# A change to a kernel

A Trainium2 kernel in raw Bass. Each change is traced through the code before it is run; then its result is given, and at the end why.

## The inputs

From the reference program:

~~~python
D_MODEL = 2048
BATCH = 1
SEQ = 256
DEPTH = 2
DIFF_HEADS = 8
DIFF_QK_DIM = 64
DIFF_V_DIM = 128
DIFF_WIDTH = DIFF_HEADS * DIFF_V_DIM
MLA_HEADS = 8
MLA_Q_RANK = 512
MLA_KV_RANK = 512
MLA_NOPE_DIM = 128
MLA_ROPE_DIM = 64
MLA_V_DIM = 128
MLA_WIDTH = MLA_HEADS * MLA_V_DIM
MIX_WIDTH = DIFF_WIDTH + MLA_WIDTH
IN_SIZES = (
    DIFF_HEADS * 2 * DIFF_QK_DIM,
    DIFF_HEADS * 2 * DIFF_QK_DIM,
    DIFF_WIDTH,
    DIFF_WIDTH,
    MLA_Q_RANK,
    MLA_KV_RANK,
    MLA_ROPE_DIM,
    MLA_WIDTH,
)
IN_WIDTH = sum(IN_SIZES)
ROPE_THETA = 10000.0
NUM_BUCKETS = 32
MAX_DISTANCE = 128
BLOCK_Q = 128
EPS = 1e-6
NEG_INF = -1e30
DEPTH_2 = 1
SSM_HEAD_DIM = 64
SSM_HEADS = D_MODEL // SSM_HEAD_DIM
D_SSM = SSM_HEADS * SSM_HEAD_DIM
SSM_GROUPS = 8
HEADS_PER_GROUP = SSM_HEADS // SSM_GROUPS
D_STATE = 128
CONV_WIDTH = 4
SSD_CHUNK = 128
D_XBC = D_SSM + 2 * SSM_GROUPS * D_STATE
ATT_HEAD_DIM = 128
ATT_HEADS = D_MODEL // ATT_HEAD_DIM
D_ATT = ATT_HEADS * ATT_HEAD_DIM
def setup_inputs(seed=0):
    out = dict(first_inputs(seed))
    for name, value in second_inputs(seed + 1).items():
        if name != "x":
            out[name + "_2"] = value
    return out
def setup_inputs(seed=0):
    import zlib
    import numpy as np
    out = dict(_drawn_inputs(seed))
    spreads = {}
    factors = {'diff_subln_g': 5.012, 'mla_q_norm_g': 8.0, 'mla_kv_norm_g': 8.0, 'conv_b_2': 5.491}
    for name, (base, spread) in spreads.items():
        noise = np.random.default_rng([zlib.crc32(name.encode()), seed]).standard_normal(out[name].shape)
        drawn = base * np.exp(spread * noise) if base else spread * noise
        out[name] = __import__('jax').numpy.asarray(drawn.astype(out[name].dtype))
    for name, factor in factors.items():
        out[name] = (out[name] * factor).astype(out[name].dtype)
    return out
~~~

## The kernel

This version passes the check below. Parts that the changes do not touch are left out, as marked.

~~~python
import math
from contextlib import ExitStack, contextmanager
import concourse.bass as bass
from concourse import mybir
F32 = mybir.dt.float32
F32R = mybir.dt.float32r
ALU = mybir.AluOpType
ACT = mybir.ActivationFunctionType
ET = mybir.EngineType
AX = mybir.AxisListType
P = 128
D = 2048
S = 256
T = S // P
DEPTH = 2
UNIT = 512
KC = 2
CHUNK = KC * UNIT
RING = 4
KT = D // P
UC = KT // KC
EPS = 1e-6
NEG = -1e30
CREDIT = 512
DH, DQK, DV = 8, 64, 128
MH, NOPE, ROPE, MV = 8, 128, 64, 128
# ... lines 27 to 35 left out
GT = UNIT // P
GROUPS = FF // UNIT
GROUP2_CHUNKS = 2 * (UC + D // UNIT * (GT // KC))
C_G, C_QG, C_KVG, C_SUB, C_LAM, C_INIT = 0, 16, 20, 24, 152, 408
C_N = 410
B_PRE, B_MLP, B_SSM, B_CW, B_CB, B_DTB, B_AL, B_DS = 0, 16, 32, 48, 176, 208, 240, 272
B_N = 304
class Mark:
    def __init__(self, sem, n, frames):
        self.sem, self.n, self.frames = sem, n, frames
class Marks:
    def __init__(self, nc, plan):
        self.nc, self.plan, self.stack = nc, plan, []
        self.count, self.named = {}, {}
        self.eng = {"pe": nc.tensor, "act": nc.scalar, "dve": nc.vector, "pool": nc.gpsimd,
                    "sp": nc.sync}
        self.handle = {}
    def add(self, name, handle, start=0):
        self.handle[name], self.count[name] = handle, start
    def stride(self, frame, sem):
        return self.plan.get((frame, sem), 0)
    @contextmanager
    def loop(self, name, n, carry=()):
# ... lines 59 to 72 left out
        for k, m in frame["marks"].items():
            self.plan[(name, "last", k)] = (m.sem, m.n)
    def done(self, ins, sem, name=None, by=1):
        ins.then_inc(self.handle[sem], by)
        self.count[sem] += by
        return self.keep(name, Mark(sem, self.count[sem], list(self.stack)))
    def keep(self, name, m):
        if name:
            self.named[name] = m
            for f in self.stack:
                f["marks"][name] = m
        return m
    def value(self, sem, n, frames, back=None):
        v = n
        for f in frames:
            st = self.stride(f["name"], sem)
            if f["live"]:
                k = f["var"]
                v = v + (k * st if st else 0)
                if f is back:
                    assert not self.plan.get("real") or n - st > 0, (sem, n, st)
# ... lines 94 to 97 left out
    def wait_value(self, eng, sem, v, alone=True):
        self.eng[eng].wait_ge(self.handle[sem], v)
        if alone and not isinstance(v, int):
            self.eng[eng].sem_inc(self.handle["holder_" + eng])
    def wait(self, eng, m):
        if m is not None:
            self.wait_value(eng, m.sem, self.value(m.sem, m.n, m.frames))
    def wait_last(self, eng, name):
        if not self.stack:
            return self.wait(eng, self.named.get(name))
# ... lines 108 to 110 left out
        last = self.plan.get((f["name"], "last", name))
        if last is None:
            return self.wait(eng, self.named.get(name))
        sem, n = last
        self.wait_value(eng, sem, self.value(sem, n, list(self.stack), back=f))
def build(nc, plan, x, layer_c, w_in, w_uq, w_ukv, w_out, rel_table, block_c, rows_c, w_in_2,
          w_out_2, w_up, w_down, c_ident, c_tri, c_mask, c_bucket, c_rope, out):
    with ExitStack() as ctx:
        def sb(name, shape, dt=F32):
            return ctx.enter_context(nc.sbuf_tensor(name, shape, dt))
        def sem(name):
            return ctx.enter_context(nc.semaphore(name))
        M = Marks(nc, plan)
        pe, act, dve, pool, sp = nc.tensor, nc.scalar, nc.vector, nc.gpsimd, nc.sync
        wait, done, last, keep = M.wait, M.done, M.wait_last, M.keep
# ... lines 126 to 128 left out
        a_hi = sb("a_hi", [P, KT, S], F32R)
        a_lo = sb("a_lo", [P, KT, S], F32R)
        b_hi = sb("b_hi", [P, 2 * GT, S], F32R)
        b_lo = sb("b_lo", [P, 2 * GT, S], F32R)
        xres = sb("xres", [P, T, D])
        ident = sb("ident", [P, P])
# ... lines 135 to 139 left out
        bc = sb("bc", [P, B_N])
        ARENA = 21 * 1024
        arena = sb("arena", [P, ARENA])
        stat = sb("stat", [P, 128])
        def cut(at, *shape):
            n = 1
            for v in shape:
                n *= v
            assert at + n <= ARENA, (at, n)
            ap = arena[:, at:at + n]
            if len(shape) == 2:
                return ap.rearrange("p (a b) -> p a b", b=shape[1])
            if len(shape) == 3:
                return ap.rearrange("p (a b c) -> p a b c", b=shape[1], c=shape[2])
            return ap
        pg = ctx.enter_context(nc.psum_tensor("pg", [P, 2, 2, 512], F32))
        pa = ctx.enter_context(nc.psum_tensor("pa", [P, 4, 512], F32))
        bias_dram = nc.dram_tensor("bias_scratch", (P, DH, 512), F32, kind="Internal").ap()
        for e in ("pe", "act", "dve", "pool"):
            M.add(e, sem(f"progress_{e}"), CREDIT)
            M.eng[e].sem_inc(M.handle[e], CREDIT)
        for e in ("pe", "act", "dve", "pool", "sp"):
            M.handle["holder_" + e] = sem(f"holder_{e}")
        landed = [sem(f"landed{s}") for s in range(RING)]
        M.add("rounded", sem("rounded"))
        M.add("split", sem("split"), RING)
        dve.sem_inc(M.handle["split"], RING)
        M.add("used", sem("used"))
        M.count["unit"] = 0
        M.add("out_a", sem("out_a"), 2)
        M.add("out_v", sem("out_v"), 2)
        act.sem_inc(M.handle["out_a"], 2)
        dve.sem_inc(M.handle["out_v"], 2)
# ... lines 173 to 178 stand in the diff
        def stream():
            c = [0]
            def load(src, n, k, base):
                s = c[0] % RING
                num = base + c[0]
                M.wait_value("sp", "split", num + 1)
                dst = raw[:, s, 0:k * n].rearrange("p (k n) -> p k n", k=k)
                sp.dma_start(dst, src.rearrange("(k p) n -> p k n", p=P)).then_inc(landed[s], 32)
                c[0] += 1
            def units(w, col, n, base, chunks=UC):
# ... lines 189 to 195 left out
            with sp.Fori(0, DEPTH) as l:
                lb = l * LAYER_CHUNKS
                win = w_in[bass.ds(l * D, D), :]
# ... lines 199 to 236 left out
            def down(g, base):
                c0 = c[0]
                with sp.Fori(0, D // UNIT // 2) as u:
                    for j in range(RING):
                        e, k = j // (GT // KC), j % (GT // KC)
                        load(w_down[bass.ds(g + k * KC * P, KC * P),
                                    bass.ds(u * (2 * UNIT) + e * UNIT, UNIT)], UNIT, KC, base + u * RING)
                c[0] = c0 + D // UNIT * (GT // KC)
# ... lines 245 to 265 left out
        def split_next():
            s = M.count["rounded"] % RING
            M.count[f"landed{s}"] += 32
            M.wait_value("act", f"landed{s}", here(f"landed{s}"), alone=False)
            if chunk_no[0]:
                M.wait_value("act", "used", here("used"), alone=False)
            done(act.copy(w_hi[:, s, :], raw[:, s, :]), "rounded")
            M.wait_value("dve", "rounded", here("rounded"), alone=False)
# ... lines 274 to 276 left out
        def host(steps):
            hosted["at"], hosted["steps"] = 0, steps
            for f in steps.get(-1, ()):
                f()
        def multiply(emit):
            s = M.count["used"] % RING
            M.wait_value("pe", "split", here("used") + RING + 1, alone=False)
# ... lines 284 to 289 left out
        def column_chunk(s, k0, par, first, final, a0):
            ins = None
            for kk in range(KC):
                for f in range(4):
# ... lines 294 to 297 left out
                    for n, (l, r) in enumerate(((wh, ah), (wh, al), (wl, ah))):
                        ins = pe.matmul(o, l, r, start=(first and kk == 0 and f % 2 == 0 and n == 0),
# ... lines 300 to 302 left out
        def narrow_chunk(s, k0, par, first, final, n, kc):
            ins = None
            for kk in range(kc):
                wh, wl = w_hi[:, s, kk * n:(kk + 1) * n], w_lo[:, s, kk * n:(kk + 1) * n]
                ah, al = a_hi[:, k0 + kk, :], a_lo[:, k0 + kk, :]
                for m, (l, r) in enumerate(((wh, ah), (wh, al), (wl, ah))):
                    ins = pe.matmul(pg[0:n, par, 0, 0:S], l, r, start=(first and kk == 0 and m == 0),
                                    stop=(final and kk == kc - 1 and m == 2))
            return ins
        def row_chunk(s, k0, par, first, final, a0, act_hi=None, act_lo=None, n=UNIT, kc=KC):
            ins = None
            for kk in range(kc):
                wh, wl = w_hi[:, s, kk * n:(kk + 1) * n], w_lo[:, s, kk * n:(kk + 1) * n]
                for t in range(T):
                    ah = (act_hi or a_hi)[:, a0 + k0 + kk, t * P:(t + 1) * P]
                    al = (act_lo or a_lo)[:, a0 + k0 + kk, t * P:(t + 1) * P]
                    for m, (l, r) in enumerate(((ah, wh), (ah, wl), (al, wh))):
                        ins = pe.matmul(pg[:, par, t, 0:n], l, r,
# ... lines 321 to 323 left out
        def unit(kind, evac, chunks=UC, a0=0, n=UNIT, kc=KC, hi=None, lo=None, after=None):
            par = M.count["unit"] % 2
            M.wait_value("pe", "out_a", here("unit") + 1)
            M.wait_value("pe", "out_v", here("unit") + 1)
# ... lines 328 to 354 left out
        def fence(engines=("pe", "act", "dve", "pool"), on=("pe", "act", "dve", "pool"), gemm=True):
            for e in engines:
                for o in on + (("used", "out_a", "out_v") if gemm else ()):
                    M.wait_value(e, o, here(o))
        def rstd(ss, dst, width):
            n = ss.shape[1]
            m = done(dve.tensor_scalar(ss, ss, 1.0 / width, EPS, ALU.mult, ALU.add), "dve")
            wait("pool", m)
            return done(pool.tensor_tensor(dst, ss, cvals[:, 1:2].to_broadcast([P, n]), ALU.pow), "pool")
        def transposer(src, a0, gain=None, diag=None, banks=(0, 1, 2, 3), free=None):
            def turn(kp):
                b = banks[kp % len(banks)]
                last("pe", f"bank{b}")
                for kk in range(2):
                    for t in range(T):
                        k = 2 * kp + kk
                        o = pa[:, b, kk * S + t * P:kk * S + (t + 1) * P]
                        if diag is None:
                            ins = pe.transpose(o, src(t)[:, k * P:(k + 1) * P], ident[:, :])
                        else:
                            ins = pe.matmul(o, src(t)[:, k * P:(k + 1) * P], diag(t), start=True,
                                            stop=True)
                m = done(ins, "pe")
                wait("act", m)
                wait("dve", m)
                if free:
                    free(kp)
                if gain is None:
                    dst_h = a_hi[:, a0 + 2 * kp:a0 + 2 * kp + 2, :]
                    dst_l = a_lo[:, a0 + 2 * kp:a0 + 2 * kp + 2, :]
                    ps = pa[:, b, :].rearrange("p (k s) -> p k s", k=2)
                    h = done(act.copy(dst_h, ps), "act")
                    wait("dve", h)
                    return done(dve.tensor_tensor(dst_l, ps, dst_h.bitcast(F32), ALU.subtract), "dve",
                                f"bank{b}")
                for kk in range(2):
                    k = 2 * kp + kk
                    h = done(act.activation(a_hi[:, a0 + k, :], pa[:, b, kk * S:(kk + 1) * S], ACT.Copy,
                                            scale=gain[:, k:k + 1]), "act")
                wait("dve", h)
                for kk in range(2):
                    k = 2 * kp + kk
                    m = done(dve.scalar_tensor_tensor(a_lo[:, a0 + k, :], pa[:, b, kk * S:(kk + 1) * S],
                                                      gain[:, k:k + 1], a_hi[:, a0 + k, :].bitcast(F32),
                                                      ALU.mult, ALU.subtract), "dve", f"bank{b}")
                return m
            return turn
        def feed(turn, n, ahead=3):
            marks = {}
            def bring(kp):
                marks[kp] = turn(kp)
            steps = {k: [] for k in range(-1, n)}
            for kp in range(n):
                steps[max(kp - ahead, -1)].append(lambda kp=kp: bring(kp))
            for kp in range(n):
                steps[kp - 1].append(lambda kp=kp: wait("pe", marks[kp]))
            return steps
        def square_sums(srcs, tmps, ss):
            for i, (src, tmp) in enumerate(zip(srcs, tmps)):
                if i % 2 == 0:
                    a = done(act.activation(tmp, src, ACT.Square, accum_out=ss[:, i:i + 1]), "act")
                else:
                    v = done(dve.tensor_tensor_reduce(tmp, src, src, 1.0, 0.0, ALU.mult, ALU.add,
# ... lines 418 to 430 stand in the diff
            wait("dve", done(dve.tensor_tensor(two, parts[:, :, 0:2], parts[:, :, 2:4], ALU.add), "dve"))
            wait("dve", done(dve.tensor_tensor(ss, two[:, :, 0:1], two[:, :, 1:2], ALU.add), "dve"))
            return stat[:, 8:10]
        def diag_of(ready, n=T):
            wait("dve", ready)
            for i in range(n):
                m = done(dve.tensor_scalar(diags[:, i, :], ident[:, :], stat[:, 40 + i:41 + i], None,
                                           ALU.mult), "dve")
            return m
        def norm_diag(srcs, tmps, width):
            n = len(srcs)
            for m in square_sums(srcs, tmps, stat[:, 32:32 + n]):
                wait("dve", m)
            wait("pe", diag_of(rstd(stat[:, 32:32 + n], stat[:, 40:40 + n], width), n))
# ... lines 445 to 459 stand in the diff
            n = 2 * maps
            ot = pa[:, 1, 0:S] if maps == 1 else pa[:, 3, S:2 * S]
            mx, neg, den, rec = (stat[:, base + n * i:base + n * (i + 1)] for i in range(4))
            box = {}
            def stage_step():
                last("pool", "scored")
                last("pool", "maxed")
                box["staged"] = stage()
            def score_step():
                wait("pe", box["staged"])
# ... lines 470 to 472 left out
                last("dve", f"turned{e}")
                for mm in range(maps):
                    for i, (a, b, m0) in enumerate(ROWS):
                        k = 2 * mm + i
                        m = done(dve.tensor_tensor_reduce(
                            sc[e][:, mm, a:b], pa[:, mm, a:b], mask[:, m0:m0 + b - a], scale, 3.0 * NEG,
                            ALU.add, ALU.max, mx[:, k:k + 1]), "dve", "maxed")
                wait("dve", m)
                m = done(dve.tensor_scalar(neg, mx, -1.0, None, ALU.mult), "dve")
# ... lines 482 to 489 left out
                box["tile"], box["weighed"] = weights(e, m, rec, box["rec"])
            def turn_step():
                wait("pe", box["weighed"])
                last("pe", "pt_copied")
                for b in range(3):
                    ins = pe.transpose(pa[:, 2, b * P:(b + 1) * P], box["tile"][:, b * P:(b + 1) * P],
                                       ident[:, :])
                m = done(ins, "pe", f"turned{e}")
                wait("act", m)
                last("act", "applied")
                box["pt"] = done(act.copy(pt, pa[:, 2, 0:3 * P]), "act", "pt_copied")
            def apply_step():
                wait("pe", box["pt"])
                last("pe", "finished")
                if maps == 2:
                    last("pe", "moved")
                o = pa[:, 3, 0:2 * P].rearrange("p (t v) -> p t v", t=2)
                pe.matmul(o[:, 0, :], pt[:, 0:P], v(0), start=True, stop=True)
                pe.matmul(o[:, 1, :], pt[:, P:2 * P], v(0), start=True, stop=False)
                m = done(pe.matmul(o[:, 1, :], pt[:, 2 * P:3 * P], v(1), start=False, stop=True), "pe",
                         "applied")
                if turned is not None:
# ... lines 512 to 530 stand in the diff
                    fs.append(h[rank])
                    if rank == 1 and i + 1 < len(heads):
                        fs.append(heads[i + 1][0])
            return steps
        def flat(ap):
            return ap.rearrange("p a s -> p (a s)")
        bucket = cut(0, 512)
        table = cut(512, DH)
        bias = cut(19456, DH, S)
        vec = cut(1024, DH, 512)
        diags = cut(18176, 4, P)
        rope = sb("rope", [P, T, 2, ROPE])
        vecs = bias_dram.rearrange("p h j -> (p h j)")
        skew = bass.AP(tensor=vecs.tensor, offset=vecs.offset + P - 1,
                       ap=[[DH * 512 - 1, P], [512, DH], [1, S]])
        for dst, src in ((bucket[0:33, :], c_bucket), (table[0:32, :], rel_table)):
            act.dma_start(dst, src).then_inc(M.handle["ld_table"], 16)
        M.count["ld_table"] = 2 * 16
        sp.dma_start(ident[:, :], c_ident).then_inc(M.handle["ld_x"], 16)
        for t in range(T):
            sp.dma_start(xres[:, t, :], x[t * P:(t + 1) * P, :]).then_inc(M.handle["ld_x"], 16)
        M.count["ld_x"] = 3 * 16
        for dst, src in ((tri[:, :], c_tri), (masks[:, :, :], c_mask), (bc[:, :], block_c),
                         (rope[:, :, :, :], c_rope)):
            act.dma_start(dst, src).then_inc(M.handle["ld_const"], 16)
        M.count["ld_const"] = 4 * 16
# ... lines 557 to 562 stand in the diff
        for h in range(DH):
            if h >= 4:
                wait("pe", vmarks[h - 4])
            m = done(pe.matmul(pa[:, h % 4, :], table[0:33, h:h + 1].to_broadcast([33, P]),
                               bucket[0:33, :], start=True, stop=True), "pe")
            e, fn = (("act", act.copy), ("dve", dve.tensor_copy))[h % 2]
            wait(e, m)
            vmarks[h] = done(fn(vec[:, h, :], pa[:, h % 4, :]), e)
        stream()
        for e in ("pe", "act", "dve"):
            M.wait_value(e, "ld_x", M.count["ld_x"])
# ... lines 574 to 582 left out
        tmp = cut(8 * 1024, T, D)
        rt = cut(14 * 1024, T, 1152)
        q_s, k_s, b_st = (cut(16640 + S * i, S) for i in range(3))
        sc = [cut(17408, 2, 3 * P), cut(14 * 1024, 2, 3 * P)]
        w_s = cut(18176, 3 * P)
        pt_s = cut(18560, 3 * P)
        og = cut(18944, T, P)
# ... lines 590 to 595 stand in the diff
            M.count["ld_layer"] += 16
        load_layer(0)
        norm_diag([xres[:, t, :] for t in range(T)], [tmp[:, t, :] for t in range(T)], D)
        for h in (DH - 2, DH - 1):
            wait("act", vmarks[h])
        act.dma_start(bias_dram, vec[:, :, :]).then_inc(vec_out, 16)
        pool.wait_ge(vec_out, 16)
        pool.dma_start(bias[:, :, :], skew).then_inc(M.handle["ld_bias"], 16)
        M.count["ld_bias"] = 16
        for _ in range(RING):
            split_next()
        with M.loop("layer", DEPTH) as l:
            for e in ("act", "dve"):
                M.wait_value(e, "ld_layer", here("ld_layer"))
            for i in range(2):
                m = done(dve.tensor_tensor_reduce(lamt[:, i, :], lc[:, C_LAM + 128 * i:C_LAM + 128 * i + 64],
                                                  lc[:, C_LAM + 128 * i + 64:C_LAM + 128 * i + 128], 1.0,
                                                  0.0, ALU.mult, ALU.add, stat[:, 60 + i:61 + i]), "dve")
            wait("act", m)
            m = done(act.activation(stat[:, 60:62], stat[:, 60:62], ACT.Exp), "act")
            wait("dve", m)
            m = done(dve.tensor_tensor(stat[:, 62:63], stat[:, 61:62], stat[:, 60:61], ALU.subtract), "dve")
# ... lines 618 to 625 left out
            for e in ("act", "dve", "pool"):
                M.wait_value(e, "ld_bias", M.count["ld_bias"])
                M.wait_value(e, "ld_const", M.count["ld_const"])
# ... lines 629 to 644 left out
            def diff_head(h, e):
# ... lines 646 to 649 left out
                def score():
                    for mm in range(2):
                        r = slice(mm * DQK, (mm + 1) * DQK)
                        pe.matmul(pa[:, mm, 0:P], q_s[r, 0:P], k_s[r, 0:P], start=True, stop=True)
                        ins = pe.matmul(pa[:, mm, P:3 * P], q_s[r, P:S], k_s[r, 0:S], start=True,
# ... lines 655 to 670 left out
                def finish(_, o, rec, m, rm):
                    ss, rs = stat[:, 80:82], stat[:, 82:84]
# ... lines 673 to 678 left out
                    m = rstd(ss, rs, DV)
                    wait("dve", m)
                    for t in range(T):
                        m = done(dve.scalar_tensor_tensor(og[:, t, :], o[:, t, :], rs[:, t:t + 1],
                                                          tok[:, t, bass.ds(h * DV + 1024, DV)],
                                                          ALU.mult, ALU.mult), "dve")
                    return m
                return head(0, stage, score, 2, b_st, DQK ** -0.5, weights, pt_s,
                            lambda t: tok[:, t, bass.ds(h * DV, DV)], finish, og,
                            (flat(b_hi[:, bass.ds(h, 1), :]), flat(b_lo[:, bass.ds(h, 1), :])))
            for b in range(4):
                last("pe", f"bank{b}")
            for e in ("out_a", "out_v"):
# ... lines 692 to 698 stand in the diff
            host({})
            fence()
            norm_diag([tok[:, t, 2048 + UNIT * i:2048 + UNIT * (i + 1)] for i in range(2) for t in range(T)],
                      [tmp[:, t, UNIT * i:UNIT * (i + 1)] for i in range(2) for t in range(T)], QR)
            turn_c = [transposer(lambda t, i=i: tok[:, t, 2048 + UNIT * i:2048 + UNIT * (i + 1)], 4 * i,
                                 lc[:, gc:gc + 4], lambda t, i=i: diags[:, 2 * i + t, :],
                                 banks=(2 * i, 2 * i + 1)) for i, gc in ((0, C_QG), (1, C_KVG))]
            def turn_kr():
                wait("pe", kr_there)
                for t in range(T):
                    ins = pe.transpose(pa[:, 3, t * ROPE:(t + 1) * ROPE], kr_f[0:ROPE, t * P:(t + 1) * P],
                                       ident[0:ROPE, 0:ROPE])
                wait("act", done(ins, "pe"))
# ... lines 712 to 717 stand in the diff
            host(steps)
            unit("row", copy_rows(lambda t: tok[:, t, 2048:2048 + UNIT]), chunks=2, a0=0)
            host({})
            fence(("dve",), on=())
            for t in range(T):
                cs = rope[:, t, 0, :]
                sn = rope[:, t, 1, :]
                half = ROPE // 2
                for src, dst, heads in ((tok[:, t, 2048:2560], rt[:, t, 0:512], MH),
                                        (kr[:, t, :], rt[:, t, 512:576], 1)):
                    s3 = src.rearrange("p (h c) -> p h c", h=heads)
                    d3 = dst.rearrange("p (h c) -> p h c", h=heads)
                    rot = rt[:, t, 576:576 + ROPE * heads].rearrange("p (h c) -> p h c", h=heads)
                    def bcast(v):
                        return v.unsqueeze(1).to_broadcast([P, heads, v.shape[-1]])
                    last("dve", "rope_add")
                    done(dve.tensor_tensor(rot[:, :, 0:half], s3[:, :, half:ROPE], bcast(sn[:, 0:half]),
                                           ALU.mult), "dve")
                    done(dve.tensor_tensor(rot[:, :, half:ROPE], s3[:, :, 0:half], bcast(sn[:, half:ROPE]),
                                           ALU.mult), "dve")
                    m = done(dve.tensor_tensor(d3, s3, bcast(cs), ALU.mult), "dve")
# ... lines 739 to 744 left out
            def turn_roped():
# ... lines 746 to 752 left out
                for t in range(T):
                    ins = pe.transpose(pa[:, 2, t * P:(t + 1) * P], krd[:, t, :], ident[:, :])
# ... lines 755 to 760 left out
            host({3: [lambda: [wait("pe", m) for m in latent_kv]], 7: [turn_roped]})
# ... lines 762 to 771 left out
            def latent_head(hp, e):
# ... lines 773 to 777 left out
                def score():
                    k_h = flat(qkT[:, bass.ds(hp * 4 + (MH + e), 1), :])
                    for (a, b, _), qc, nk in zip(ROWS, (slice(0, P), slice(P, S)), (P, S)):
                        pe.matmul(pa[:, 0, a:b], q_s[:, qc], k_h[:, 0:nk], start=True, stop=False)
                        ins = pe.matmul(pa[:, 0, a:b], b_st[r, qc], krT[r, 0:nk], start=False, stop=True)
                    return ins
                def finish(_, o, rec, m, rm):
                    wait("dve", m)
                    for t in range(T):
                        m = done(dve.scalar_tensor_tensor(
                            og[:, t, :], o[:, t, :], rec[:, t:t + 1],
                            tok[:, t, bass.ds(hp * (4 * MV) + (e * MV + 3072), MV)], ALU.mult, ALU.mult),
                            "dve")
                    return m
                return head(e % 2, stage, score, 1, masks[:, 0, :], (NOPE + ROPE) ** -0.5,
                            lambda _, m, rec, rm: (sc[e % 2][:, 0, :], m), pt_s,
                            lambda t: tok[:, t, bass.ds(hp * (4 * MV) + e * MV, MV)], finish, og,
                            (flat(a_hi[:, bass.ds(hp * 4 + (8 + e), 1), :]),
                             flat(a_lo[:, bass.ds(hp * 4 + (8 + e), 1), :])))
            def add_x(u, e):
                def evac(par):
                    xs = [xres[:, t, bass.ds(u * (2 * UNIT) + e * UNIT, UNIT)] for t in range(T)]
                    done(dve.tensor_tensor(xs[0], xs[0], pg[:, par, 0, :], ALU.add), "dve")
                    return act.nop(), dve.tensor_tensor(xs[1], xs[1], pg[:, par, 1, :], ALU.add)
                return evac
# ... lines 803 to 826 stand in the diff
            M.wait_value("pool", "dve", here("dve"))
            pool.dma_start(rows, rows_c[i * P:(i + 1) * P, :]).then_inc(M.handle["ld_layer"], 16)
# ... lines 829 to 845 stand in the diff
        with M.loop("qk2", 3) as u:
            for e in range(2):
                unit("col", copy_cols(lambda half: qkT2[:, bass.ds(u * 8 + (8 + 4 * e + 2 * half), 2), :]))
        with M.loop("v2", 2) as u:
            for e in range(2):
                unit("row", copy_rows(lambda t: v2t[:, t, bass.ds(u * (2 * UNIT) + e * UNIT, UNIT)]))
        sc[0], sc[1] = cut(17408, 1, 3 * P), cut(17408 + 384, 1, 3 * P)
        def dilated_head(hp, e):
            def stage():
                return done(pool.tensor_copy(q_s, flat(qkT2[:, bass.ds(hp * 8 + e, 1), :])), "pool")
            def score():
                k_h = flat(qkT2[:, bass.ds(hp * 8 + (AH + e), 1), :])
                pe.matmul(pa[:, 0, 0:P], q_s[:, 0:P], k_h[:, 0:P], start=True, stop=True)
                return pe.matmul(pa[:, 0, P:3 * P], q_s[:, P:S], k_h[:, 0:S], start=True, stop=True)
            def finish(_, o, rec, m, rm):
                wait("dve", m)
                for t in range(T):
                    m = done(dve.tensor_scalar(v2t[:, t, bass.ds(hp * (8 * AD) + e * AD, AD)], o[:, t, :],
                                               rec[:, t:t + 1], None, ALU.mult), "dve")
                return m
            return head(e % 2, stage, score, 1, masks[:, 1, :], AD ** -0.5,
                        lambda _, m, rec, rm: (sc[e % 2][:, 0, :], m), pt_s,
                        lambda t: v2t[:, t, bass.ds(hp * (8 * AD) + e * AD, AD)], finish)
        fence(("act", "dve", "pool"))
        fence(("pe",), gemm=False)
        with M.loop("z", 2) as u:
            host(schedule([dilated_head(u, e) for e in range(8)],
                          [(k, min(k + 2, 15), min(k + 3, 15)) for k in (0, 2, 4, 6, 8, 10, 11, 13)]))
            for e in range(2):
                unit("row", copy_rows(lambda t: z[:, t, bass.ds(u * (2 * UNIT) + e * UNIT, UNIT)]))
        host({})
        fence(("act", "dve", "pool"))
        for t in range(T):
            done(act.activation(z[:, t, :], z[:, t, :], ACT.Silu), "act")
        dt = cut(16 * 1024, T, SH)
# ... lines 881 to 887 stand in the diff
        m = done(ins, "pe")
        wait("dve", m)
        m = done(dve.tensor_copy(dt, pa[:, 3, 0:T * SH].rearrange("p (t c) -> p t c", t=T)), "dve", "bank3")
        wait("dve", m)
        A = 16 * 1024 + 64
        n2 = T * SH
# ... lines 894 to 898 left out
        def chain(ins):
            m = done(ins, "dve")
            wait("dve", m)
            return m
        chain(dve.tensor_tensor(dt, dt, bc[:, B_DTB:B_DTB + SH].unsqueeze(1).to_broadcast([P, T, SH]),
                                ALU.add))
        chain(dve.tensor_scalar(v1, dtf, -1.0, None, ALU.mult))
        m = chain(dve.tensor_tensor(v1, v1, dtf, ALU.min))
        wait("act", m)
        done(act.activation(aneg, bc[:, B_AL:B_AL + SH], ACT.Exp), "act")
# ... lines 909 to 956 left out
        def silu_tiles(u, e):
            wait("act", Mark("out_v", M.count["out_v"], list(M.stack)))
# ... lines 959 to 964 left out
        def turn_x(i):
            def step():
# ... lines 967 to 971 left out
                for kk in range(2):
                    for t in range(T):
                        ins = pe.transpose(pa[:, b, (t * 2 + kk) * P:(t * 2 + kk + 1) * P],
                                           xbc[:, 2 * i + kk, t * P:(t + 1) * P], ident[:, :])
                wait("act", done(ins, "pe"))
# ... lines 977 to 979 left out
        steps = {2 + 2 * i: [turn_x(i)] for i in range(8)}
        steps[19] = [dt_sums]
        last_unit = 3 * UC
        def tile_free(kp):
            M.wait_value("act", "used", M.count["used"])
# ... lines 985 to 1006 left out
        mix = cut(4 * 1024, T, D)
        def scan_group(g, e):
            x_g = xs[:, :, bass.ds(g * (HPG * HD), HPG * HD)].rearrange("p t (r c) -> p t r c", r=HPG)
            box = {}
# ... lines 1011 to 1016 left out
            def score():
                wait("pe", box["staged"])
# ... lines 1019 to 1028 left out
                for r in range(HPG):
                    for t in range(T):
                        ins = pe.matmul(pa[:, 1 + r // 2, (r % 2) * S + t * P:(r % 2) * S + (t + 1) * P],
# ... lines 1032 to 1056 left out
            def apply():
                wait("pe", box["m"])
                wait("pe", box["x"])
                last("pe", "summed")
                for r in range(HPG):
# ... lines 1062 to 1064 left out
                    ins = pe.matmul(o[1], dec[:, r, 2 * P:3 * P], xdt[:, 1, r, :], start=False, stop=True)
# ... lines 1066 to 1100 left out
        fence(("pool",))
        load_row(1)
        turn_z = transposer(lambda t: z[:, t, :], 0, bc[:, B_SSM:B_SSM + KT], banks=(0, 1, 2))
# ... lines 1104 to 1107 left out
        host(feed(turn_group, UC))
        tmp3 = cut(12 * 1024, T, D)
        def gained(i):
            c = slice(i * UNIT, (i + 1) * UNIT)
            square_part([mix[:, t, c] for t in range(T)], [tmp3[:, t, c] for t in range(T)], i)
            wait("dve", Mark("out_v", M.count["out_v"], []))
            for t in range(T):
                done(dve.tensor_tensor(tmp2[:, t, c], mix[:, t, c], rows[:, c], ALU.mult), "dve")
        M.wait_value("dve", "ld_layer", here("ld_layer"))
        for i in range(D // UNIT):
            unit("row", put(mix, i // 2, i % 2, True))
            gained(i)
        host({})
        m = rstd(sum_parts(), stat[:, 42:44], D)
        wait("dve", m)
# ... lines 1123 to 1132 stand in the diff
                for i in range(2):
                    r = h_t[:, b, i, :]
                    last("act", f"hidden{b}")
                    m = done(act.activation(r, pg[:, par, i, :], ACT.Relu), "act")
                    wait("act", m)
                    m = done(act.activation(r, r, ACT.Square), "act")
                    wait("act", m)
                    r3 = r.rearrange("p (f s) -> p f s", f=2)
                    hh = b_hi[:, 4 * b + 2 * i:4 * b + 2 * i + 2, :]
                    hl = b_lo[:, 4 * b + 2 * i:4 * b + 2 * i + 2, :]
# ... lines 1143 to 1168 stand in the diff
        for t in range(T):
            done(dve.tensor_tensor(tmp2[:, t, :], mix[:, t, :], rows, ALU.mult), "dve")
            m = done(act.activation(tmp3[:, t, :], mix[:, t, :], ACT.Square, accum_out=stat[:, t:t + 1]),
                     "act")
        wait("dve", m)
        wait("dve", rstd(stat[:, 0:2], stat[:, 2:4], D))
        for t in range(T):
            m = done(dve.scalar_tensor_tensor(xres[:, t, :], tmp2[:, t, :], stat[:, 2 + t:3 + t],
                                              xres[:, t, :], ALU.mult, ALU.add), "dve")
            wait("act", m)
            act.dma_start(out[t * P:(t + 1) * P, :], xres[:, t, :]).then_inc(stored, 16)
        act.wait_ge(stored, T * 16)
    return M.plan
def _rope_consts(np):
# ... lines 1183 to 1188 left out
    t = np.stack([np.cos(ang), sin], axis=1).astype(np.float32)
# ... lines 1190 to 1207 left out
    return np.stack([causal, dil], axis=1).astype(np.float32)
def kernel(**inputs):
# ... lines 1210 to 1213 left out
    def cols(v):
# ... lines 1215 to 1252 left out
~~~

## The check

Each version is built for the chip and then run in the instruction-level simulator with its race detector on. The run must end, and the outputs must be finite and agree with the reference within bounds. A version can fail by a data race, a semaphore race, a deadlock, NaN or inf, wrong values, a read of memory that it has not written, or a refusal by the build. The simulator fills memory that was never written with NaN and refuses most reads of bytes that still belong to an earlier tile.

## Change 1, to the kernel above

~~~diff
--- before.py
+++ after.py
@@ -173,6 +173,8 @@
         for n in ("ld_x", "ld_table", "ld_const", "ld_layer", "ld_bias"):
             M.add(n, sem(n))
         vec_out = sem("vec_out")
+        M.add("hidden", sem("hidden"), CREDIT)
+        dve.sem_inc(M.handle["hidden"], CREDIT)
         stored = sem("stored")
         def here(name):
             return M.value(name, M.count[name], M.stack)
@@ -418,13 +420,14 @@
                                                       ss[:, i:i + 1]), "dve")
             return a, v
         parts = stat[:, 0:2 * T * 2].rearrange("p (t i) -> p t i", t=T)
-        def square_part(srcs, tmps, i):
+        gained_parts = stat[:, 16:16 + 4 * T].rearrange("p (t i) -> p t i", t=T)
+        def square_part(srcs, tmps, i, parts=parts):
             M.wait_value("act", "out_v", here("out_v"))
             for t in range(T):
                 m = done(act.activation(tmps[t], srcs[t], ACT.Square, accum_out=parts[:, t, i:i + 1]), "act",
                          "parts")
             return m
-        def sum_parts():
+        def sum_parts(parts=parts):
             last("dve", "parts")
             two = stat[:, 12:16].rearrange("p (t i) -> p t i", t=T)
             ss = stat[:, 8:10].rearrange("p (t i) -> p t i", t=T)
@@ -445,15 +448,24 @@
         def scaled_halves(ops, tmps):
             done(dve.memset(parts, 0.0), "dve", "parts")
             for t in range(T):
-                for i in range(1 + t):
-                    n = D // (1 + t)
-                    cols = slice(i * n, (i + 1) * n)
+                for i in range(2):
+                    cols = slice(i * (D // 2), (i + 1) * (D // 2))
                     m = done(ops(t, cols), "dve")
                     last("act", "parts")
                     wait("act", m)
                     done(act.activation(tmps[t][:, cols], xres[:, t, cols], ACT.Square,
                                         accum_out=parts[:, t, i:i + 1]), "act", "parts")
             wait("pe", diag_of(rstd(sum_parts(), stat[:, 40:42], D)))
+        def move(turned, dest, ot):
+            last("pe", "finished")
+            last("pe", "moved")
+            for t in range(T):
+                ins = pe.transpose(ot[:, t * P:(t + 1) * P], turned[:, t, :], ident[:, :])
+            m = done(ins, "pe", "out_turned")
+            wait("act", m)
+            m = done(act.copy(dest[0], ot), "act")
+            wait("dve", m)
+            return done(dve.tensor_tensor(dest[1], ot, dest[0].bitcast(F32), ALU.subtract), "dve", "moved")
         ROWS = ((0, P, P), (P, 3 * P, 0))
         def head(e, stage, score, maps, mask, scale, weights, pt, v, finish, turned=None, dest=None):
             base = 64 + 32 * e
@@ -512,19 +524,12 @@
                     last("dve", "out_turned")
                 box["finished"] = keep("finished", finish(e, o, rec, m, box["rec"]))
             def move_step():
-                wait("pe", box["finished"])
-                last("pe", "moved")
-                for t in range(T):
-                    ins = pe.transpose(ot[:, t * P:(t + 1) * P], turned[:, t, :], ident[:, :])
-                m = done(ins, "pe", "out_turned")
-                wait("act", m)
-                m = done(act.copy(dest[0], ot), "act")
-                wait("dve", m)
-                done(dve.tensor_tensor(dest[1], ot, dest[0].bitcast(F32), ALU.subtract),
-                     "dve", "moved")
+                move(turned, dest, ot)
             return stage_step, score_step, turn_step, apply_step, move_step
-        def schedule(heads, at):
+        def schedule(heads, at, carried=None):
             steps = {-1: [heads[0][0]]}
+            if carried:
+                steps[carried[0]] = [carried[1]]
             for i, (h, when) in enumerate(zip(heads, at)):
                 for rank, slot in enumerate(when, 1):
                     fs = steps.setdefault(slot, [])
@@ -557,6 +562,7 @@
         done(dve.memset(cvals[:, 1:2], -0.5), "dve")
         m_tab = done(dve.memset(table[32:33, :], 1.0), "dve")
         done(dve.memset(ones[:, :], 1.0), "dve")
+        done(dve.memset(cut(18944, S), 0.0), "dve")
         M.wait_value("pe", "ld_table", M.count["ld_table"])
         wait("pe", m_tab)
         vmarks = {}
@@ -590,6 +596,7 @@
         junk = cut(19200, P)
         lamt = cut(19200, 2, 64)
         gain_f = cut(14 * 1024, D)
+        sq_tmp = cut(12 * 1024, T, UNIT)
         def load_layer(l):
             M.wait_value("pool", "dve", here("dve"))
             pool.dma_start(lc[:, :], layer_c[bass.ds(l * P, P), :]).then_inc(M.handle["ld_layer"], 16)
@@ -692,7 +699,10 @@
                 M.wait_value("pe", e, here(e))
             with M.loop("c_zb", 2) as u:
                 host(schedule([diff_head(u * 4 + e, e) for e in range(4)],
-                              [(0, 3, 4, 6), (4, 7, 8, 10), (7, 10, 11, 13), (11, 14, 15, 15)]))
+                              [(0, 3, 4, 7), (4, 7, 8, 11), (7, 10, 11, 14), (11, 14, 15)],
+                              (1, lambda: move(og, (flat(b_hi[:, bass.ds(DH - 1 - u * 4, 1), :]),
+                                                    flat(b_lo[:, bass.ds(DH - 1 - u * 4, 1), :])),
+                                               pa[:, 3, S:2 * S]))))
                 for e in range(2):
                     unit("row", copy_rows(lambda t: tok[:, t, bass.ds(u * (2 * UNIT) + (2048 + e * UNIT),
                                                                       UNIT)]))
@@ -712,6 +722,8 @@
                 done(act.copy(kr, pa[:, 3, 0:T * ROPE].rearrange("p (t c) -> p t c", t=T)), "act", "bank3")
             steps = feed(turn_c[0], 2)
             steps[0].insert(0, turn_kr)
+            steps[-1].append(lambda: move(og, (flat(b_hi[:, DH - 1:DH, :]), flat(b_lo[:, DH - 1:DH, :])),
+                                          pa[:, 2, 0:S]))
             latent_kv = []
             steps[0].append(lambda: latent_kv.append(turn_c[1](0)))
             steps[1].append(lambda: latent_kv.append(turn_c[1](1)))
@@ -803,24 +815,36 @@
             fence(("pe",), gemm=False)
             with M.loop("out_diff", 2) as u:
                 host(schedule([latent_head(u, e) for e in range(4)],
-                              [(0, 2, 3, 4), (1, 3, 4, 5), (3, 5, 6, 7), (4, 6, 7, 7)]))
+                              [(0, 2, 3, 4), (1, 3, 4, 5), (3, 5, 6, 7), (4, 6, 7)],
+                              (0, lambda: move(og, (flat(a_hi[:, bass.ds(u * 4 + (DH - 1), 1), :]),
+                                                    flat(a_lo[:, bass.ds(u * 4 + (DH - 1), 1), :])),
+                                               pa[:, 1, 0:S]))))
                 for e in range(2):
                     unit("row", add_x(u, e), chunks=UC // 2, hi=b_hi, lo=b_lo)
-            host({})
-            fence(("pe",), gemm=False)
-            fence(("pool",), gemm=False)
+            tail = {}
+            def move_tail():
+                tail["m"] = move(og, (flat(a_hi[:, KT - 1:KT, :]), flat(a_lo[:, KT - 1:KT, :])), pa[:, 1, 0:S])
+            host({-1: [lambda: last("pe", "moved")], 0: [move_tail], 2: [lambda: wait("pe", tail["m"])]})
+            last("pool", "applied")
+            last("pool", "finished")
             pool.dma_start(gain_f, rows_c[0:P, :]).then_inc(M.handle["ld_layer"], 16)
             M.count["ld_layer"] += 16
             for u in range(2):
                 for e in range(2):
                     unit("row", add_x(u, e), chunks=UC // 2, a0=8)
                     i = 2 * u + e
-                    if i < 3:
-                        square_part([xres[:, t, i * UNIT:(i + 1) * UNIT] for t in range(T)],
-                                    [tmp[:, t, i * UNIT:(i + 1) * UNIT] for t in range(T)], i)
+                    c = slice(i * UNIT, (i + 1) * UNIT)
+                    square_part([xres[:, t, c] for t in range(T)], [sq_tmp[:, t, :] for t in range(T)], i)
+                    if i == 0:
+                        M.wait_value("dve", "ld_layer", here("ld_layer"))
+                    wait("dve", Mark("out_v", M.count["out_v"], list(M.stack)))
+                    for t in range(T):
+                        m = done(dve.tensor_tensor(tmp[:, t, c], xres[:, t, c], gain_f[:, c], ALU.mult), "dve")
+                    wait("act", m)
+                    square_part([tmp[:, t, c] for t in range(T)], [sq_tmp[:, t, :] for t in range(T)], i,
+                                gained_parts)
             fence()
             load_layer(l + 1)
-            square_part([xres[:, t, 3 * UNIT:] for t in range(T)], [tmp[:, t, 3 * UNIT:] for t in range(T)], 3)
             wait("pe", diag_of(rstd(sum_parts(), stat[:, 40:42], D)))
         rows = cut(18 * 1024, D)
         def load_row(i):
@@ -829,17 +853,26 @@
             M.count["ld_layer"] += 16
         tmp2 = cut(8 * 1024, T, D)
         xt, st = [xres[:, t, :] for t in range(T)], [tmp2[:, t, :] for t in range(T)]
-        M.wait_value("dve", "ld_layer", here("ld_layer"))
         z = cut(0, T, D)
         qkT2 = cut(4 * 1024, 32, S)
         v2t = cut(12 * 1024, T, D)
-        done(dve.tensor_copy(stat[:, 42:44], stat[:, 40:42]), "dve")
-        wait("dve", Mark("dve", M.count["dve"], []))
-        scaled_halves(lambda t, c: dve.scalar_tensor_tensor(xres[:, t, c], xres[:, t, c],
-                                                            stat[:, 42 + t:43 + t], gain_f[:, c],
-                                                            ALU.mult, ALU.mult), st)
-        host(feed(transposer(lambda t: xres[:, t, :], 0, bc[:, B_PRE:B_PRE + KT],
-                             lambda t: diags[:, t, :]), UC))
+        r1, r2, ss2 = stat[:, 40:42], stat[:, 44:46], stat[:, 8:10]
+        r_keep = stat[:, 42:44]
+        wait("dve", done(dve.tensor_copy(r_keep, r1), "dve"))
+        sum_parts(gained_parts)
+        for _ in range(2):
+            wait("dve", done(dve.tensor_tensor(ss2, ss2, r_keep, ALU.mult), "dve"))
+        wait("dve", rstd(ss2, r2, D))
+        wait("pe", diag_of(done(dve.tensor_tensor(r1, r_keep, r2, ALU.mult), "dve")))
+        steps = feed(transposer(lambda t: tmp2[:, t, :], 0, bc[:, B_PRE:B_PRE + KT],
+                                lambda t: diags[:, t, :], banks=(0, 1)), UC, 2)
+        def new_x():
+            for t in range(T):
+                m = done(dve.tensor_scalar(xres[:, t, :], tmp2[:, t, :], r_keep[:, t:t + 1], None, ALU.mult),
+                         "dve")
+            return m
+        steps[UC - 1] = steps.get(UC - 1, []) + [new_x]
+        host(steps)
         for e in range(2):
             unit("col", copy_cols(lambda half: qkT2[:, 4 * e + 2 * half:4 * e + 2 * half + 2, :]))
         host({})
@@ -881,7 +914,8 @@
         dt_f = cut(16896, S)
         unit("narrow", lambda par: (act.nop(), dve.tensor_copy(dt_f[0:SH, :], pg[0:SH, par, 0, 0:S])),
              chunks=1, n=SH, kc=KT)
-        fence(("pe",), on=())
+        M.wait_value("pe", "out_v", here("out_v"))
+        last("pe", "bank3")
         for t in range(T):
             ins = pe.transpose(pa[:, 3, t * SH:(t + 1) * SH], dt_f[0:SH, t * P:(t + 1) * P],
                                ident[0:SH, 0:SH])
@@ -1123,10 +1157,13 @@
         scaled_halves(lambda t, c: dve.scalar_tensor_tensor(xres[:, t, c], tmp2[:, t, c],
                                                             stat[:, 42 + t:43 + t], xres[:, t, c],
                                                             ALU.mult, ALU.add), st)
-        done(dve.memset(mix, 0.0), "dve")
-        load_row(2)
-        host(feed(transposer(lambda t: xres[:, t, :], 0, bc[:, B_MLP:B_MLP + KT],
-                             lambda t: diags[:, t, :]), UC))
+        steps = feed(transposer(lambda t: xres[:, t, :], 0, bc[:, B_MLP:B_MLP + KT],
+                                lambda t: diags[:, t, :]), UC)
+        def clear_mix():
+            done(dve.memset(mix, 0.0), "dve")
+            load_row(2)
+        steps[UC - 2].append(clear_mix)
+        host(steps)
         h_t = cut(0, 2, 2, UNIT)
         def up(b):
             def evac(par):
@@ -1143,26 +1180,25 @@
                     a = act.copy(hh, r3)
                     m = done(a, "act")
                     wait("dve", m)
-                    m = done(dve.tensor_tensor(hl, r3, hh.bitcast(F32), ALU.subtract), "dve")
+                    m = done(dve.tensor_tensor(hl, r3, hh.bitcast(F32), ALU.subtract),
+                             "hidden" if i else "dve")
                 keep(f"hidden{b}", m)
                 return act.nop(), dve.nop()
             unit("col", evac)
-        def down(b, name):
-            last("pe", f"hidden{b}")
+        def down(b, name, later=0):
+            M.wait_value("pe", "hidden", here("hidden") - later)
             with M.loop(name, 2) as u:
                 for e in range(2):
                     unit("row", put(mix, u, e, True), chunks=GT // KC, hi=b_hi[:, 4 * b:4 * b + 4, :],
                          lo=b_lo[:, 4 * b:4 * b + 4, :])
         up(0)
         host({})
-        fence(("pe",), gemm=False)
         with M.loop("groups", GROUPS // 2 - 1):
             for b in range(2):
                 up(1 - b)
-                down(b, f"down{b}")
-        fence(("pe",), gemm=False)
+                down(b, f"down{b}", 1)
         up(1)
-        down(0, "down_last0")
+        down(0, "down_last0", 1)
         down(1, "down_last1")
         fence()
         M.wait_value("dve", "ld_layer", here("ld_layer"))
~~~

### Trace

1. Hunks in order.
 - New semaphore `hidden`, start `CREDIT` (512), credited by `dve`.
 - `gained_parts` = `stat[:, 16:24]`; `square_part` and `sum_parts` take a `parts` argument.
 - `scaled_halves` always uses two halves. `move` is factored out of `move_step` and waits on `finished` and `moved` by name.
 - `schedule` gains `carried`, and the last head of a trip has no move slot.
 - `cut(18944, S)` is zeroed; `sq_tmp` = words 12288..13312.
 - `c_zb`: head 3's move goes to slot 1 of the next trip, PSUM `pa` bank 3. The tail move is in `steps[-1]` of the latent unit, `pa[:, 2, 0:S]`.
 - `out_diff`: carried move at slot 0, tail move at step 0, both in bank 1. Fences are replaced by `last` waits, and partial sums change.
 - Second block: `tmp2` is transposed in place of `xres`, banks 0 and 1, with `new_x` at the last step.
 - `dt_f`: the fence becomes an `out_v` wait and a `bank3` wait.
 - `clear_mix` moves to step 6; fences around `groups` go; `down` waits on `hidden`.

2. Semaphore `hidden`. `up` runs its `i` loop twice and only `i == 1` increments, so each `up` adds 1. `up(0)` makes 513. Trip 0: `up(1)` makes 514, and `down(0)` with `later=1` waits 513; `up(0)` makes 515, and `down(1)` waits 514. A middle trip adds 2 to each. At the end `down_last0` waits one below the count and `down_last1` waits the count. `last("act", "hidden1")` in trip 0 waits 514 - 2 = 512, already met, and stays positive. The later `up` rewriting a half of `b_hi` sits behind that half's `down` matmuls on PE. This closes.

3. `c_zb` slots. Head 0 moves at 7, head 1 applies at 8. At slot 11 head 1's move is appended before head 2's apply. At 14 head 2 moves, and at 15 head 3 applies. `finished` therefore names the right head at each move. The carried move at slot 1 precedes head 0's apply at 4, and `if maps == 2: last("pe", "moved")` guards bank 3. Destinations: `DH - 1 - u * 4` gives 7 for u=0 (filler) and 3 for u=1, the head left from trip 0. Is the filler read unwritten memory? `og` is 18944..19200 and the new memset covers exactly 256 words. Row 7 is rewritten by the tail move.

4. `out_diff` slots. The carried row is `u * 4 + 7`: 7 in trip 0 (a latent row already consumed), 11 in trip 1, which is head 3 of trip 0. Slot 4 holds head 0's move, then head 1's apply; slot 7 holds head 2's move, then head 3's apply. The tail goes to row 15. The next unit has four chunks from `a0=8`, so chunk 3 reads rows 14 and 15. The wait in step 2 comes before chunk 3, and `last("pe", "moved")` in step -1 covers rows 8 to 14. Fine.

5. `gain_f` occupies 14336..16384, over `sc[1]`. The last reader of `sc[1]` is head 3's PE transpose, ahead of `applied` on PE. The Trainium skill's TensorE page says matmuls complete in program order, so the pool wait on `applied` covers it. `finished` covers the DVE side.

6. The tail move after `c_zb`. `feed(turn_c[0], 2)` with `ahead=3` gives step -1: `bring(0)`, `bring(1)`, wait on `marks[0]`. The new line then appends `move(og, ..., pa[:, 2, 0:S])`. PE transposes into bank 2, `act.copy(dest[0], ot)` reads bank 2, then `dve.tensor_tensor(dest[1], ot, ...)` reads bank 2 under the name `moved`.

7. Who writes bank 2 next? Step 0 is `turn_kr` (bank 3), the wait on `marks[1]`, then `turn_c[1](0)`. `turn_c[1]` has `banks=(2, 3)`, and kp=0 picks bank 2. Its guard is `last("pe", "bank2")`, then four matmuls write `pa[:, 2, 0:512]`, overlapping the 256 columns that the move reads. The move ends with mark `moved`, never `bank2`, so the guard names an older DVE count.

8. Question: does some other PE wait between the two cover ACT's and DVE's reads of `ot`?
 - `marks[0]` and `marks[1]` are marks of `turn_c[0](0)` and `turn_c[0](1)`, emitted before `move`; their DVE counts are lower.
 - `wait("pe", kr_there)` uses a mark that exists before this host call.
 - `unit` waits `out_a` and `out_v` at `here("unit") + 1`. With start 2 this asks for the unit two back, before the move.
 - Chunk 0 waits `split` at `here("used") + RING + 1`, which is chunk 0's own split. Four splits are issued ahead, so that one was queued on DVE before the move.
 - The move's own PE waits, on `finished` and the previous `moved`, come before its transposes.
 - `turn_kr` makes ACT wait for PE, not the reverse.
 None reaches past the move's copy or subtraction. The interior of `multiply` is partly left out, but its printed PE wait is the `split` one.

9. Does the diagonal supply an order? `norm_diag` makes PE wait for all four diagonals before `host(steps)`, hence before the move. The `fence()` also stands before it. So PE may write bank 2 while ACT or DVE still reads it. The Trainium skill's PSUM page says engines meeting in one bank and quadrant are not arbitrated and raise a collision, with readers getting wrong data. Chunk 0's matmuls lie between in time, but delay is not an order for a race detector.

10. Remaining places. The old code had this move inside `c_zb` slot 15 in bank 3, followed by `fence()`, which waited on DVE and ACT; that cover is gone for the tail. `gained_parts` (16..24) is clear of `two` (12..16) and `ss` (8..10). Algebra: the kept scale squared times the sum of squares of `x * gain` gives the normed row's sum, and `r1 = r_keep * r2` is the right diagonal. `new_x` only reads `tmp2` and writes `xres`. `clear_mix` precedes `up(0)`'s evacuation on DVE, so PE's `hidden` wait carries it to `down`. `dt_f` is written under `out_v`, which PE waits on.

11. Weighing. The schedules, destinations, `hidden` counts and algebra hold. The bank 2 reuse has no ordering edge on any printed line, and it occurs in every layer trip, including the first. A smaller doubt is whether `DH - 1 - u * 4` is accepted as an index expression. The expected first failure is an unordered PE write against the tail move's ACT and DVE reads in PSUM bank 2.

Verdict before the run: it fails with a data race (chance of passing: 14 in 100).

### Result

The version failed with a data race.

~~~text
PsumBankConflict: PSUM bank conflict (core 0): PE WRITE(pa) and the earlier Activation READ(pa) both use PSUM bank 6, partitions 0-31, and nothing orders them: the earlier instruction is Activation instruction #216 and engine PE is only synchronized with Activation instructions through #215.
Prior Instruction I-5784 : ACT TensorCopy out=[dt.float32r@b_hi_set+1792:[[2048, 128], [1, 256]]] in=[dt.float32@pa_set+1024:[[2048, 128], [1, 256]]]  update:S[progress_act]++1
Current Instruction I-5837 :  PE Matmult out=[dt.float32@pa_set+1024:[[2048, 128], [1, 128]]] in=[dt.float32@arena_set+18432:[[21504, 128], [1, 128]], dt.float32@arena_set+2560:[[21504, 128], [1, 128]]] start_tensor_calc=True stop_tensor_calc=True tile_size=(128, 128) tile_position=(0, 0) 
~~~

## Trying a fix

Steps 7 and 8 found this. Bank 6 is `pa[:, 2]`, offset 1024; I-5784 is the tail move's `act.copy`, Activation #216, and I-5837 is a matmul of `turn_c[1](0)`. PE covers only #215. PE needs the `moved` mark before that turn.

~~~diff
--- before.py
+++ after.py
@@ -726,4 +726,5 @@
                                           pa[:, 2, 0:S]))
             latent_kv = []
+            steps[0].append(lambda: last("pe", "moved"))
             steps[0].append(lambda: latent_kv.append(turn_c[1](0)))
             steps[1].append(lambda: latent_kv.append(turn_c[1](1)))
~~~

The `moved` mark stands on the DVE subtraction, which itself waited for the ACT copy, so one PE wait orders both reads of bank 2 before the turn. The move is emitted in step -1, so no cycle arises, and no count changes. The other tail move ends before a `fence()`. The main risk is a second race among the other removed fences or in the new `sq_tmp` words, whose earlier users are partly left out. Chance of passing: 80 in 100.

The patched version failed with a data race.

~~~text
RaceCondition: Single-core race (core 0)
WRITE(arena) without proper synchronization with prior op WRITE(arena) which is Activation instruction #300, but this WRITE is only synchronized with Activation instructions through #299.
Prior Instruction I-7914 : ACT Activation out=[dt.float32@arena_set+12288:[[21504, 128], [1, 512]], dt.float32@stat_set:[[128, 128], [1, 1]]] in=[dt.float32@xres_set:[[4096, 128], [1, 512]], 0, 1, 0] func=ActivationFunctionType.Square  update:S[progress_act]++1
Current Instruction I-7932 : ACT Activation out=[dt.float32@arena_set+12288:[[21504, 128], [1, 512]], dt.float32@stat_set+16:[[128, 128], [1, 1]]] in=[dt.float32@arena_set+8192:[[21504, 128], [1, 512]], 0, 1, 0] func=ActivationFunctionType.Square  update:S[progress_act]++1
~~~

### A second try, on top of the first

The first try's cause held: the bank 6 conflict is gone, and a fault that it hid now shows. I-7914 is Activation #300, the first `square_part` of unit 0 writing `sq_tmp[:, 0, :]`, arena word 12288, with sums in `stat` 0. I-7932 is the `gained_parts` call, with sums at `stat` 16, writing the same 512 words. ACT has waited only through #299: its waits name `out_v`, which precedes the squares, and the DVE product `m`, which waits on no square. The change set this off by replacing the column slices of `tmp` with one shared `sq_tmp`. The next unit's first call writes it again. Here ACT waits for its own squares after each call; `square_part` already returns the needed mark, so both printed calls are wrapped here, which leaves its other callers alone.

~~~diff
--- before.py
+++ after.py
@@ -836,5 +836,6 @@
                     i = 2 * u + e
                     c = slice(i * UNIT, (i + 1) * UNIT)
-                    square_part([xres[:, t, c] for t in range(T)], [sq_tmp[:, t, :] for t in range(T)], i)
+                    wait("act", square_part([xres[:, t, c] for t in range(T)],
+                                            [sq_tmp[:, t, :] for t in range(T)], i))
                     if i == 0:
                         M.wait_value("dve", "ld_layer", here("ld_layer"))
@@ -843,6 +844,6 @@
                         m = done(dve.tensor_tensor(tmp[:, t, c], xres[:, t, c], gain_f[:, c], ALU.mult), "dve")
                     wait("act", m)
-                    square_part([tmp[:, t, c] for t in range(T)], [sq_tmp[:, t, :] for t in range(T)], i,
-                                gained_parts)
+                    wait("act", square_part([tmp[:, t, c] for t in range(T)],
+                                            [sq_tmp[:, t, :] for t in range(T)], i, gained_parts))
             fence()
             load_layer(l + 1)
~~~

Each returned mark belongs to the `t = 1` square, and the ACT progress count then covers `t = 0` too, so every later write of `sq_tmp` is ordered. The waits name ACT instructions already issued, so they cannot deadlock, and no count or space changes. What remains is a further fault past this point: the second block's `new_x`, the moved `clear_mix`, the `dt_f` wait or the fences taken from around `groups`. Their printed orders hold on recount. Chance of passing: 70 in 100.

The patched version passed the check.

The run confirms that both reported pairs are ordered and that no later fault shows in the simulator; the patched version was not run on a chip. The patch orders both pairs and keeps the carried moves. The first wait removes a collision that a chip could meet. The wraps order writes of scratch words that no printed line reads back, so on the printed lines they answer the race detector and change no result. That `last("pe", "moved")` names the mark just made in step -1 rests on lines 108 to 110, which are left out; the run bears it out. The wait after the fourth unit's second call is more than needed, since `fence()` follows. No run tested the two wraps apart.

## Why change 1 failed

The deciding rule for the first fault is in the message (same bank, nothing orders them) and in the Trainium skill's PSUM page: a read that meets a matmul's write there can return wrong data. A chip is therefore exposed too, though chunk 0's matmuls between the two may hide it on some runs (not run). Before the change, the move used bank 3 inside `c_zb`, and `fence()` followed.

For the second fault the rule is that two ACT writes of the same words need a wait or an explicit drain between them, because the race detector takes no order from ACT's queue alone. No printed line reads `sq_tmp` back, and only the sums in `parts` and `gained_parts` are used, so wrong values were not shown there. Before the change, each call in this loop wrote its own columns of `tmp`, and the fourth came after `fence()`.

The trace in hindsight. Steps 7 and 8 decided the first fault: the bank 2 reuse, the guard by an older name, and no other PE wait reaching the move. The message confirms the pair, on the ACT side.

The trace missed the second fault. Step 1 names `sq_tmp` and its words, but no step asks what separates two squares that write it. That fault showed once the first was cured.

Step 10 is false in "`new_x` only reads `tmp2`": it also reads `r_keep[:, t:t + 1]`, that is `stat[:, 42:44]`. The finding does not depend on it.

Step 8 rested in part on left-out lines, the setting of `kr_there` and the interior of `multiply`; the message's #215 bears it out for ACT. Step 11's doubt about `DH - 1 - u * 4` is settled, since the build accepted it. The patched version keeps the carried moves and the `hidden` counts and meets no fault there in the simulator.

To carry over. When a step that uses a PSUM bank is moved past a fence and into another bank, check that some wait orders the bank's next writer after its last readers, since a guard by the bank's name need not cover a later reader whose mark is kept under another name; and when separate scratch columns become one shared tile, check that each write of it is ordered after the one before by a wait or an explicit drain, directly or through another wait.
